# Two-layer trunk with attention, gated bidirectional recurrence and SiLU-gated feed-forward layers

A Trainium2 kernel in Tile, and a series of changes to it. Each change is traced through the code, then its result is given.

The kernel keeps the residual stream for 256 positions in four `xq` tiles and runs an attention layer, a feed-forward layer, a bidirectional gated recurrence and a second feed-forward layer over it. `chunk()` hands out weight matrices in the fixed sequence `order`, loading one ahead; `load_w` splits each into a rounded part `hi` and a remainder `lo`, and TensorE multiplies both with split activations, accumulating in four `acc` banks of PSUM. `blocks` and `project_sum` call `step()` once per contraction tile, and `step()` runs at most one due entry of `waiting`, so norm, attention and gate work is coded between projection matmuls. TensorE keeps code order, while ScalarE, VectorE, GpSimd and the DMAs are ordered by dependences on tiles and by the slot counts of each tag; `table_op` also chains the table activations in code order.

## The inputs

The reference program's inputs, by name, type and shape:

~~~text
x: float32 [1, 256, 2048]
norm_mix: float32 [2, 2048]
norm_ffn: float32 [2, 2048]
attn_w_qkv: float32 [1, 2048, 3072]
attn_q_gain: float32 [1, 128]
attn_k_gain: float32 [1, 128]
attn_w_o: float32 [1, 2048, 2048]
rnn_w_in: float32 [1, 2048, 4096]
rnn_conv_w: float32 [1, 4, 2048]
rnn_conv_b: float32 [1, 2048]
rnn_w_a: float32 [1, 2, 8, 256, 256]
rnn_b_a: float32 [1, 2, 2048]
rnn_w_i: float32 [1, 2, 8, 256, 256]
rnn_b_i: float32 [1, 2, 2048]
rnn_lambda: float32 [1, 2, 2048]
rnn_w_out: float32 [1, 2048, 2048]
ffn_w_gate: float32 [2, 2048, 5632]
ffn_w_up: float32 [2, 2048, 5632]
ffn_w_down: float32 [2, 5632, 2048]
~~~

## The kernel

This version passes the check below.

~~~python
from contextlib import ExitStack
from functools import partial
import numpy as np
import concourse.bacc as bacc
import concourse.bass as bass
import concourse.tile as tile
from concourse import mybir
from concourse._compat import with_exitstack
from concourse.bass_utils import run_bass_kernel_spmd
F32 = mybir.dt.float32
F32R = mybir.dt.float32r
AF = mybir.ActivationFunctionType
ALU = mybir.AluOpType
AX = mybir.AxisListType
P = 128
S = 256
D = 2048
KT = D // P
NQ = 16
NKV = 4
GROUP = NQ // NKV
NBLK = 8
DFF = 5632
PARTS = [16, 14, 14]
HALF = 8
COMMON = {"ss", "sq", "nv", "nr", "rsq_t", "fg", "fu"}
EPS = 1e-6
LRU_C = 8.0
GRID_W = 64
GELU_C = 0.7978845608028654
PK = {}
_o = 0
for _n, _w in (
    ("norm_mix", 32), ("norm_ffn", 32), ("conv_w", 64), ("conv_b", 16),
    ("b_a", 32), ("b_i", 32), ("lam", 32), ("gains", 4),
):
    PK[_n] = _o
    _o += _w
PKW = _o
@with_exitstack
def trunk(ctx, tc, w, out):
    nc = tc.nc
    act, dve, pool, pe, sync = nc.scalar, nc.vector, nc.gpsimd, nc.tensor, nc.sync
    cst = ctx.enter_context(tc.tile_pool(name="cst", bufs=1))
    wp = ctx.enter_context(tc.tile_pool(name="wp", bufs=3))
    xp = ctx.enter_context(tc.tile_pool(name="xp", bufs=16))
    tp = ctx.enter_context(tc.tile_pool(name="tp", bufs=2))
    scope = [tp]
    ps_a = ctx.enter_context(tc.tile_pool(name="ps_a", bufs=4, space=bass.MemoryType.PSUM))
    ps_m = ctx.enter_context(tc.tile_pool(name="ps_m", bufs=4, space=bass.MemoryType.PSUM))
    uid = [0]
    def nm(s):
        uid[0] += 1
        return f"{s}_{uid[0]}"
    def tmp(tag, shape=(P, S), dt=F32, bufs=2):
        pl = tp if tag in COMMON else scope[-1]
        return pl.tile(list(shape), dt, tag=tag, name=nm(tag), bufs=bufs)
    def load_w(src, kt, pieces=1):
        parts = []
        for a in range(0, kt, HALF):
            n = min(HALF, kt - a)
            raw = wp.tile([P, HALF, P], F32, tag="raw", name=nm("raw"), bufs=6)
            hi = wp.tile([P, HALF, P], F32R, tag="hi", name=nm("hi"), bufs=5)
            lo = wp.tile([P, HALF, P], F32R, tag="lo", name=nm("lo"), bufs=5)
            for i in range(0, n, n // pieces):
                sl = slice(i, i + n // pieces)
                sync.dma_start(out=raw[:, sl, :], in_=src[:, a + i : a + sl.stop, :])
                act.copy(hi[:, sl, :], raw[:, sl, :])
                dve.tensor_tensor(lo[:, sl, :], raw[:, sl, :], hi[:, sl, :].bitcast(F32), ALU.subtract)
            parts += [(hi[:, i, :], lo[:, i, :]) for i in range(n)]
        return parts
    order = [(w["w_qkv"][h % 24], KT) for h in range(NQ, NQ + 24)]
    order += [(w["w_o"][j], KT) for j in range(KT)]
    def ffn_order(l):
        at = np.cumsum([0] + PARTS)
        units = [[(w[f"w_{m}{l}"][i], KT) for m in ("gate", "up")] for i in range(at[-1])]
        seq = units[: at[1]]
        for p, n in enumerate(PARTS):
            more = units[at[p + 1] : at[p + 2]] if p + 1 < len(PARTS) else []
            seq += more[:1] + [[(w[f"w_down{l}_{p}"][j], n) for j in range(KT)]] + more[1:]
        return sum(seq, [])
    order += ffn_order(0)
    for b in range(NBLK):
        order += [(w["w_in"][k + 2 * b + i], KT) for k in (0, KT) for i in range(2)]
    order += [(w["w_out"][j], KT) for j in range(KT)]
    order += ffn_order(1)
    loaded = []
    taken = [0]
    def chunk(ahead=1):
        n = taken[0]
        taken[0] += 1
        while len(loaded) < min(n + 1 + ahead, len(order)):
            loaded.append(load_w(*order[len(loaded)], pieces=1 if loaded else 2))
        got, loaded[n] = loaded[n], None
        return got
    clock = [0]
    waiting = []
    def later(delay, fn):
        waiting.append((clock[0] + delay, fn))
    def step():
        clock[0] += 1
        due = [i for i, (t, _) in enumerate(waiting) if t <= clock[0]]
        if due:
            waiting.pop(due[0])[1]()
    def flush():
        while waiting:
            waiting.pop(0)[1]()
    def new_acc():
        return ps_a.tile([P, 2 * S], F32, tag="acc", name=nm("acc"))
    def blocks(acc, wt, xs, k0, k1):
        for k in range(k0, k1):
            hi, lo = wt[k]
            pe.matmul(acc, hi, xs[k], start=(k == 0), stop=False)
            pe.matmul(acc[:, S:], lo, xs[k][:, :S], start=False, stop=(k == len(wt) - 1))
            step()
    def project(wt, xs):
        acc = new_acc()
        blocks(acc, wt, xs, 0, len(wt))
        return acc
    def project_sum(wt, xs):
        acc = new_acc()[:, :S]
        for k, (hi, lo) in enumerate(wt):
            pe.matmul(acc, hi, xs[k][:, :S], start=(k == 0), stop=False)
            pe.matmul(acc, hi, xs[k][:, S:], start=False, stop=False)
            pe.matmul(acc, lo, xs[k][:, :S], start=False, stop=(k == len(wt) - 1))
            step()
        return acc
    def evac(acc, tag):
        t = tmp(tag)
        act.copy(t, acc[:, S:])
        dve.tensor_tensor(t, acc[:, :S], t, ALU.add)
        return t
    def split(dst, src):
        dve.tensor_copy(dst[:, :S], src)
        dve.tensor_tensor(dst[:, S:], src, dst[:, :S].bitcast(F32), ALU.subtract)
    xq = [cst.tile([P, 4, S], F32, tag=f"x{k}", name=f"x{k}") for k in range(KT // 4)]
    x_sb = [xq[k // 4][:, k % 4, :] for k in range(KT)]
    pk = cst.tile([P, PKW], F32, tag="pk", name="pk")
    at = ctx.enter_context(ExitStack())
    ap = at.enter_context(tc.tile_pool(name="ap", bufs=2))
    scope.append(ap)
    cn = ap.tile([P, 2 * S + 2 * P], F32, tag="cn", name="cn", bufs=1)
    ones = cst.tile([P, P], F32, tag="ones", name="ones")
    eps_t = cst.tile([P, 1], F32, tag="eps", name="eps_t")
    act.dma_start(out=pk, in_=w["pk"])
    pool.memset(ones, 1.0)
    pool.memset(eps_t, EPS)
    rope_c, rope_s = cn[:, :S], cn[:, S : 2 * S]
    ident, perm = cn[:, 2 * S : 2 * S + P], cn[:, 2 * S + P :]
    def col(name, i):
        o = PK[name] + i
        return pk[:, o : o + 1]
    class Norm:
        def __init__(self, gname, gofs):
            self.g = (gname, gofs)
            self.xs = []
            self.ss = tmp("ss", bufs=1)
        def add(self, k):
            self.scale(k)
            self.square(k, pool)
        def scale(self, k):
            g = col(self.g[0], self.g[1] + k)
            t = xp.tile([P, 2 * S], F32R, tag="xg", name=nm("xg"), bufs=16)
            act.activation(t[:, :S], x_sb[k], AF.Copy, scale=g)
            dve.scalar_tensor_tensor(t[:, S:], x_sb[k], g, t[:, :S].bitcast(F32), ALU.mult, ALU.subtract)
            self.xs.append(t)
        def square(self, k, eng):
            sq = self.ss if k == 0 else tmp("sq", bufs=4)
            if eng is act:
                act.activation(sq, x_sb[k], AF.Square)
            else:
                eng.tensor_tensor(sq, x_sb[k], x_sb[k], ALU.mult)
            if k:
                pool.tensor_tensor(self.ss, self.ss, sq, ALU.add)
        def finish_later(self):
            later(5, self.finish)
        def finish(self):
            pst = ps_m.tile([P, 2 * S], F32, tag="pm", name=nm("pm"))
            pe.matmul(pst[:, :S], ones, self.ss, start=True, stop=True)
            self.v = tmp("nv", bufs=1)
            dve.tensor_scalar(self.v, pst[:, :S], 1.0 / D, EPS, ALU.mult, ALU.add)
            self.r = rsqrt(self.v, "nr")
    def rsqrt(v, tag):
        r = tmp(tag)
        t = tmp("rsq_t")
        table_act(t, v, AF.Ln)
        table_act(r, t, AF.Exp, scale=-0.5)
        dve.tensor_tensor(t, v, r, ALU.mult)
        dve.scalar_tensor_tensor(t, t, -0.5, r, ALU.mult, ALU.mult)
        dve.scalar_tensor_tensor(r, t, 1.5, r, ALU.add, ALU.mult)
        return r
    def add_residual(j, acc, norm):
        dve.tensor_tensor(x_sb[j], x_sb[j], acc[:, :S], ALU.add)
        dve.tensor_tensor(x_sb[j], x_sb[j], acc[:, S:], ALU.add)
        if norm is not None:
            norm.add(j)
    prev = [None]
    def table_op(i):
        if prev[0] is not None:
            tc.add_manual_dep(
                i.ins, prev[0].ins.name,
                mybir.DependencyInfo(mybir.DependencyClass.NoSync, mybir.DependencyReason.DATA),
                reason="activation tables",
            )
        prev[0] = i
    def table_act(*a, **k):
        table_op(act.activation(*a, **k))
    def ln_exp_tables():
        table_op(act.preload_act_table_set("natural_log_exp_and_others"))
    ln_exp_tables()
    n0 = Norm("norm_mix", 0)
    for i in range(4):
        sync.dma_start(out=xq[i], in_=w["x"][:, 4 * i : 4 * i + 4, :])
        if i == 0:
            first = chunk(0)
    for k in range(KT):
        n0.scale(k)
    for k in range(KT):
        n0.square(k, act if k % 2 else pool)
    act.dma_start(out=cn, in_=w["cn"])
    eb = ap.tile([P, S], F32, tag="eb", name="eb", bufs=1)
    def first_rms():
        n0.finish()
        dve.tensor_scalar(eb, n0.v, EPS, None, ALU.mult)
    acc0 = project(first, n0.xs)
    later(10, first_rms)
    rope = []
    for i, sc in ((0, float(P) ** -0.5), (2, 1.0)):
        c = ap.tile([P, S], F32, tag=f"rc{i}", name=f"rc{i}", bufs=1)
        s = ap.tile([P, S], F32, tag=f"rs{i}", name=f"rs{i}", bufs=1)
        dve.tensor_scalar(c, rope_c, col("gains", i), sc, ALU.mult, ALU.mult)
        dve.tensor_scalar(s, rope_s, col("gains", i + 1), sc, ALU.mult, ALU.mult)
        rope.append((c, s))
    def head_norm_rope(acc, tabs, dst, then=None, delay=6):
        c, s = tabs
        y = evac(acc, "hy")
        sq = tmp("hsq")
        act.activation(sq, y, AF.Square)
        a = tmp("ha")
        pool.tensor_tensor(a, y, c, ALU.mult)
        def stage():
            pst = ps_m.tile([P, 2 * S], F32, tag="pm", name=nm("pm"))
            pe.matmul(pst[:, :S], ones, sq, start=True, stop=True)
            pe.matmul(pst[:, S:], perm, y, start=True, stop=True)
            v = tmp("hv")
            dve.scalar_tensor_tensor(v, pst[:, :S], 1.0 / P, eb, ALU.mult, ALU.add)
            f = rsqrt(v, "hf")
            b = tmp("hb")
            dve.tensor_tensor(b, pst[:, S:], s, ALU.mult)
            pool.tensor_tensor(a, a, b, ALU.add)
            dve.tensor_tensor(dst, a, f, ALU.mult)
            if then:
                later(14, then)
        later(delay, stage)
    kT = [ap.tile([P, S], F32, tag=f"kT{h}", name=f"kT{h}", bufs=1) for h in range(NKV)]
    vt = [ap.tile([P, 2, P], F32, tag=f"vt{h}", name=f"vt{h}", bufs=1) for h in range(NKV)]
    for h in range(NKV):
        acc = project(chunk(), n0.xs) if h else acc0
        head_norm_rope(acc, rope[1], kT[h], delay=10 if h else 14)
    def value(h, acc):
        t = evac(acc, "hy")
        dve.tensor_tensor(t, t, n0.r, ALU.mult)
        def stage():
            pst = ps_m.tile([P, 2 * S], F32, tag="pm", name=nm("pm"))
            for a in range(2):
                pe.transpose(pst[:, a * P : (a + 1) * P], t[:, a * P : (a + 1) * P], ident)
            act.copy(vt[h][:].rearrange("p a d -> p (a d)"), pst[:, :S])
        later(9, stage)
    for h in range(NKV):
        value(h, project(chunk(), n0.xs))
    def attend(h, acc, dst):
        q = tmp("hq")
        g = h // GROUP
        def scores():
            sc = ps_m.tile([P, 2, S], F32, tag="pm", name=nm("pm"))
            for a in range(2):
                pe.matmul(sc[:, a, :], q[:, a * P : (a + 1) * P], kT[g], start=True, stop=True)
            mx = tmp("mx", (P, 2))
            dve.tensor_reduce(mx, sc, AX.X, ALU.max, negate=True)
            pr = tmp("pr", (P, 2, S))
            sm = tmp("sm", (P, 2))
            for a in range(2):
                table_act(pr[:, a, :], sc[:, a, :], AF.Exp, bias=mx[:, a : a + 1], accum_out=sm[:, a : a + 1])
            rs = tmp("rs", (P, 2))
            dve.reciprocal(rs, sm)
            for a in range(2):
                dve.tensor_scalar(pr[:, a, :], pr[:, a, :], rs[:, a : a + 1], None, ALU.mult)
            def turn():
                pt = ps_m.tile([P, 2, S], F32, tag="pm", name=nm("pm"))
                for b in range(2):
                    for a in range(2):
                        pe.transpose(pt[:, b, a * P : (a + 1) * P], pr[:, a, b * P : (b + 1) * P], ident)
                pT = tmp("pT", (P, 2, S))
                act.copy(pT, pt)
                def values():
                    po = ps_m.tile([P, 2 * S], F32, tag="pm", name=nm("pm"))
                    for b in range(2):
                        pe.matmul(po[:, :S], vt[g][:, b, :], pT[:, b, :], start=(b == 0), stop=(b == 1))
                    split(dst, po[:, :S])
                later(6, values)
            later(11, turn)
        head_norm_rope(acc, rope[0], q, scores)
    def act_tile():
        return xp.tile([P, 2 * S], F32R, tag="act", name=nm("act"), bufs=18)
    o_t = [act_tile() for _ in range(NQ)]
    for h in range(NQ):
        attend(h, project(chunk(h < NQ - 1), n0.xs), o_t[h])
    nf = Norm("norm_ffn", 0)
    head = [(new_acc(), chunk(1 - j)) for j in range(2)]
    for acc, wt in head:
        blocks(acc, wt, o_t, 0, 12)
    flush()
    at.close()
    scope.pop()
    for j in range(KT):
        if j < 2:
            acc, wt = head[j]
            blocks(acc, wt, o_t, 12, KT)
        else:
            acc = project(chunk(), o_t)
        add_residual(j, acc, nf)
    nf.finish_later()
    def ffn(l, norm, nxt):
        def unit(i):
            g = evac(project(chunk(), norm.xs), "fg")
            u = evac(project(chunk(), norm.xs), "fu")
            dve.tensor_tensor(g, g, norm.r, ALU.mult)
            pool.tensor_tensor(u, u, norm.r, ALU.mult)
            table_act(g, g, AF.Silu)
            dve.tensor_tensor(g, g, u, ALU.mult)
            h = act_tile()
            split(h, g)
            return h
        bounds = np.cumsum([0] + PARTS)
        hid = [unit(i) for i in range(PARTS[0])]
        for p, n in enumerate(PARTS):
            last = p == len(PARTS) - 1
            cur = hid
            hid = [] if last else [unit(bounds[p + 1])]
            for j in range(KT):
                acc = project(chunk(), cur)
                add_residual(j, acc, nxt if last else None)
                if last and nxt is None:
                    sync.dma_start(out=out[:, j, :], in_=x_sb[j])
            if not last:
                hid += [unit(i) for i in range(bounds[p + 1] + 1, bounds[p + 2])]
        if nxt is not None:
            nxt.finish_later()
    nr = Norm("norm_mix", KT)
    ffn(0, nf, nr)
    rt = ctx.enter_context(ExitStack())
    scope.append(rt.enter_context(tc.tile_pool(name="rp", bufs=2)))
    lam = pk[:, PK["lam"] : PK["lam"] + 32]
    cs = cst.tile([P, 32], F32, tag="cs", name="cs")
    ncs = cst.tile([P, 32], F32, tag="ncs", name="ncs")
    e, s, s2, q = (tmp(f"lr{i}", (P, 32), bufs=1) for i in range(4))
    dve.tensor_scalar(s, lam, -1.0, None, ALU.mult)
    dve.tensor_tensor(e, lam, s, ALU.max)
    table_act(e, e, AF.Exp, scale=-1.0)
    dve.tensor_scalar(s2, e, 2.0, None, ALU.add)
    dve.reciprocal(s2, s2)
    dve.tensor_tensor(e, e, s2, ALU.mult)
    dve.tensor_tensor(s2, e, e, ALU.mult)
    dve.tensor_scalar(q, s2, 2.0 / 15.0, 2.0 / 13.0, ALU.mult, ALU.add)
    for d in (11, 9, 7, 5, 3, 1):
        dve.tensor_tensor(q, q, s2, ALU.mult)
        dve.tensor_scalar(q, q, 2.0 / d, None, ALU.add)
    dve.tensor_tensor(q, q, e, ALU.mult)
    dve.scalar_tensor_tensor(q, s, 0.0, q, ALU.max, ALU.add)
    dve.tensor_scalar(cs, q, LRU_C, None, ALU.mult)
    dve.tensor_scalar(ncs, q, -LRU_C, None, ALU.mult)
    def conv_branch(ct):
        acc = project_sum(chunk(), nr.xs)
        b = tmp("cb", (P, S + 4))
        pool.memset(b[:, 0:2], 0.0)
        pool.memset(b[:, S + 2 : S + 4], 0.0)
        dve.tensor_tensor(b[:, 2 : S + 2], acc, nr.r, ALU.mult)
        xc = tmp("xc", bufs=4)
        act.activation(xc, b[:, 0:S], AF.Identity, bias=col("conv_b", ct), scale=col("conv_w", ct))
        for k in range(1, 4):
            dve.scalar_tensor_tensor(xc, b[:, k : k + S], col("conv_w", KT * k + ct), xc, ALU.mult, ALU.add)
        xs = tmp("xs", (P, 2 * S), F32R, bufs=3)
        split(xs, xc)
        return xc, xs
    def gelu_branch(ct):
        acc = project_sum(chunk(), nr.xs)
        y = tmp("fg")
        dve.tensor_tensor(y, acc, nr.r, ALU.mult)
        t = tmp("fu")
        pool.tensor_tensor(t, y, y, ALU.mult)
        pool.tensor_scalar(t, t, 0.044715, 1.0, ALU.mult, ALU.add)
        pool.tensor_tensor(t, t, y, ALU.mult)
        return y, t
    def load_gates(b, i):
        raw = tmp("graw", (P, HALF, P), bufs=1)
        hi = tmp("ghi", (P, HALF, P), F32R, bufs=1)
        lo = tmp("glo", (P, HALF, P), F32R, bufs=1)
        sync.dma_start(out=raw, in_=w["w_gates"][b, :, HALF * i : HALF * i + HALF, :])
        act.copy(hi, raw)
        pool.tensor_tensor(lo, raw, hi[:].bitcast(F32), ALU.subtract)
        return hi, lo
    class Block:
        def __init__(self, b):
            self.b = b
            self.gw = {}
            self.xcs, self.ys, self.gls = [], [], []
            self.gate, self.th, self.hs = {}, {}, {}
        def load(self, i):
            self.gw[i] = load_gates(self.b, i)
        def gelu(self):
            for y, t in self.ys:
                table_act(t, t, AF.Sigmoid, scale=2.0 * GELU_C)
                gl = tmp("gl")
                pool.tensor_tensor(gl, y, t, ALU.mult)
                self.gls.append(gl)
        def gates(self, g):
            b = self.b
            hi, lo = self.gw[g // 2]
            pst = ps_m.tile([P, 2 * S], F32, tag="pm", name=nm("pm"))
            for j in range(2):
                o = pst[:, j * S : (j + 1) * S]
                for k in range(2):
                    m = 4 * (g % 2) + 2 * k + j
                    x = self.xcs[k][1]
                    pe.matmul(o, hi[:, m, :], x[:, :S], start=(k == 0), stop=False)
                    pe.matmul(o, hi[:, m, :], x[:, S:], start=False, stop=False)
                    pe.matmul(o, lo[:, m, :], x[:, :S], start=False, stop=(k == 1))
            for j in range(2):
                bias = col("b_a" if g < 2 else "b_i", (g % 2) * KT + 2 * b + j)
                sg = tmp(f"sg{g}")
                table_act(sg, pst[:, j * S : (j + 1) * S], AF.Sigmoid, bias=bias)
                if g >= 2:
                    pool.tensor_tensor(sg, sg, self.xcs[j][0], ALU.mult)
                else:
                    self.th[g, j] = tmp("th", bufs=4)
                    c = g * KT + 2 * b + j
                    table_act(self.th[g, j], sg, AF.Tanh, scale=cs[:, c : c + 1])
                self.gate[g, j] = sg
        def decay(self, d, j):
            a, th, c = self.gate[d, j], self.th[d, j], d * KT + 2 * self.b + j
            table_act(a, a, AF.Exp, scale=ncs[:, c : c + 1])
            q = tmp("aq")
            pool.tensor_tensor(q, a, a, ALU.mult)
            dve.scalar_tensor_tensor(th, q, 1.0, th, ALU.add, ALU.mult)
        def scan(self, d, j):
            a, th = self.gate[d, j], self.th[d, j]
            table_act(th, th, AF.Sqrt)
            dve.tensor_tensor(th, th, self.gate[2 + d, j], ALU.mult)
            h = tmp("h")
            if d == 0:
                dve.tensor_tensor_scan(h, a, th, 0.0, ALU.mult, ALU.add)
            else:
                dve.tensor_tensor_scan(h[:, ::-1], a[:, ::-1], th[:, ::-1], 0.0, ALU.mult, ALU.add)
            self.hs[d] = h
            if d == 1:
                h = self.hs[0]
                pool.tensor_tensor(h, h, self.hs[1], ALU.add)
                pool.tensor_tensor(h, h, self.gls[j], ALU.mult)
                split(g_t[2 * self.b + j], h)
    g_t = [act_tile() for _ in range(KT)]
    units = [(d, j) for j in range(2) for d in range(2)]
    for b in range(NBLK):
        blk = Block(b)
        blk.xcs = [conv_branch(2 * b + i) for i in range(2)]
        blk.load(0)
        blk.ys = [gelu_branch(2 * b + i) for i in range(2)]
        tight = b == NBLK - 1
        at_ = (1, 2, 4, 14, 15, 16, 16, 16, 16, 18, 19, 20, 21) if tight else (1, 2, 5, 17, 20, 22, 24, 26, 28, 33, 38, 43, 48)
        work = [blk.gelu]
        work += [partial(blk.gates, g) for g in range(4)]
        work += [partial(blk.decay, *u) for u in units]
        work += [partial(blk.scan, *u) for u in units]
        for t, fn in zip(at_, work):
            later(t, fn)
        later(at_[2], partial(blk.load, 1))
    nf = Norm("norm_ffn", KT)
    head = [(new_acc(), chunk(1 - j)) for j in range(2)]
    for acc, wt in head:
        blocks(acc, wt, g_t, 0, KT - 2)
    flush()
    rt.close()
    scope.pop()
    for j in range(KT):
        if j < 2:
            acc, wt = head[j]
            blocks(acc, wt, g_t, KT - 2, KT)
        else:
            acc = project(chunk(), g_t)
        add_residual(j, acc, nf)
    nf.finish_later()
    ffn(1, nf, None)
def _tiles(a):
    k, n = a.shape
    return np.ascontiguousarray(a.reshape(k // P, P, n // P, P).transpose(2, 1, 0, 3))
def _feat(a):
    return a.reshape(-1, P).T
def _consts():
    f = np.float32
    nf = P // 4
    freqs = f(10000.0) ** (-np.arange(nf, dtype=f) / f(nf))
    p = np.arange(P)
    t = np.arange(S)
    axis, half, fr = p // 64, (p % 64) // 32, freqs[p % 32]
    pos = np.where(axis[:, None] == 0, (t // GRID_W)[None, :], (t % GRID_W)[None, :]).astype(f)
    ang = pos * fr[:, None]
    sgn = np.where(half == 0, f(-1.0), f(1.0))[:, None]
    eye = np.eye(P, dtype=f)
    return np.ascontiguousarray(np.concatenate([np.cos(ang), np.sin(ang) * sgn, eye, eye[p ^ 32]], 1).astype(f))
def kernel(**inp):
    inp = {k: np.asarray(v) for k, v in inp.items()}
    swap = np.arange(P) ^ 32
    gq, gk = inp["attn_q_gain"][0], inp["attn_k_gain"][0]
    pk = np.concatenate(
        [
            _feat(inp["norm_mix"]), _feat(inp["norm_ffn"]), _feat(inp["rnn_conv_w"][0]),
            _feat(inp["rnn_conv_b"][0]), _feat(inp["rnn_b_a"][0]), _feat(inp["rnn_b_i"][0]),
            _feat(inp["rnn_lambda"][0]), np.stack([gq, gq[swap], gk, gk[swap]], 1),
        ],
        1,
    )
    arr = {
        "x": np.ascontiguousarray(inp["x"][0].reshape(S, KT, P).transpose(2, 1, 0)),
        "pk": np.ascontiguousarray(pk),
        "cn": _consts(),
        "w_qkv": _tiles(inp["attn_w_qkv"][0]),
        "w_o": _tiles(inp["attn_w_o"][0]),
        "w_in": _tiles(inp["rnn_w_in"][0]),
        "w_out": _tiles(inp["rnn_w_out"][0]),
    }
    gates = np.concatenate([inp["rnn_w_a"][0], inp["rnn_w_i"][0]], 0)
    gates = gates.reshape(4, NBLK, 2, P, 2, P).transpose(1, 3, 0, 2, 4, 5)
    arr["w_gates"] = np.ascontiguousarray(gates).reshape(NBLK, P, 16, P)
    for l in range(2):
        arr[f"w_gate{l}"] = _tiles(inp["ffn_w_gate"][l])
        arr[f"w_up{l}"] = _tiles(inp["ffn_w_up"][l])
        r0 = 0
        for p, n in enumerate(PARTS):
            arr[f"w_down{l}_{p}"] = _tiles(inp["ffn_w_down"][l][r0 * P : (r0 + n) * P])
            r0 += n
    nc = bacc.Bacc("TRN2", target_bir_lowering=False, num_devices=1)
    w = {n: nc.dram_tensor(f"in_{n}_dram", a.shape, F32, kind="ExternalInput").ap() for n, a in arr.items()}
    out = nc.dram_tensor("out_0_dram", (P, KT, S), F32, kind="ExternalOutput").ap()
    with tile.TileContext(nc, schedule_with_timeline_sim=True) as tc:
        with tc.manual_schedule(engines={mybir.EngineType.PE}):
            trunk(tc, w, out)
    r = run_bass_kernel_spmd(nc, [{f"in_{n}_dram": a for n, a in arr.items()}], core_ids=[0])
    got = np.asarray(r.results[0]["out_0_dram"])
    return np.ascontiguousarray(got.transpose(2, 1, 0)).reshape(1, S, D)
~~~

## The check

Each version is built for the chip and then run in the instruction-level simulator with its race detector on. The run must end, and the outputs must be finite and agree with the reference within bounds. A version can fail by a data race (a PSUM bank conflict among them), a semaphore race, a deadlock, NaN or inf, wrong values, a read of memory that it has not written, or a refusal by the build. The simulator fills memory that was never written with NaN and refuses most reads of bytes that still belong to an earlier tile. Tile gives a tile its slot at its first write; tiles of one tag take their slots in the order in which the code first writes them, while other ready work may be reordered; a deadlock over slots is found when the kernel is built.

## Change 1, to the kernel above

~~~diff
--- before.py
+++ after.py
@@ -64,6 +64,9 @@
             lo = wp.tile([P, HALF, P], F32R, tag="lo", name=nm("lo"), bufs=5)
             for i in range(0, n, n // pieces):
                 sl = slice(i, i + n // pieces)
+                if pieces > 1:
+                    k = (a + i) // 4
+                    sync.dma_start(out=xq[k], in_=w["x"][:, 4 * k : 4 * k + 4, :])
                 sync.dma_start(out=raw[:, sl, :], in_=src[:, a + i : a + sl.stop, :])
                 act.copy(hi[:, sl, :], raw[:, sl, :])
                 dve.tensor_tensor(lo[:, sl, :], raw[:, sl, :], hi[:, sl, :].bitcast(F32), ALU.subtract)
@@ -80,8 +83,10 @@
             seq += more[:1] + [[(w[f"w_down{l}_{p}"][j], n) for j in range(KT)]] + more[1:]
         return sum(seq, [])
     order += ffn_order(0)
-    for b in range(NBLK):
-        order += [(w["w_in"][k + 2 * b + i], KT) for k in (0, KT) for i in range(2)]
+    for b in range(-1, NBLK):
+        xin = range(2 * b + 2, 2 * b + 4) if b + 1 < NBLK else []
+        yin = range(KT + 2 * b, KT + 2 * b + 2) if b >= 0 else []
+        order += [(w["w_in"][c], KT) for c in (*xin, *yin)]
     order += [(w["w_out"][j], KT) for j in range(KT)]
     order += ffn_order(1)
     loaded = []
@@ -173,7 +178,7 @@
             if k:
                 pool.tensor_tensor(self.ss, self.ss, sq, ALU.add)
         def finish_later(self):
-            later(5, self.finish)
+            later(10, self.finish)
         def finish(self):
             pst = ps_m.tile([P, 2 * S], F32, tag="pm", name=nm("pm"))
             pe.matmul(pst[:, :S], ones, self.ss, start=True, stop=True)
~~~

The change loads each `xq[k]` inside the first `load_w` as well as in the existing loop, reorders the `w_in` entries of `order`, and delays `finish` to ten steps. Two things are to be checked: whether the `chunk()` calls of `conv_branch` and `gelu_branch` take the `w_in` tiles in the order in which `order` lists them, and whether both writes of each `xq[k]` precede its reads.

`conv_branch` and `gelu_branch` each call `chunk()` once, and the loop around them is unchanged: per `b` it runs `conv_branch(2 * b + i)` twice, then `gelu_branch(2 * b + i)` twice. `conv_branch(ct)` needs `w_in[ct]`; `gelu_branch(ct)` needs `w_in[16 + ct]`. The new `order` lists 0, 1, then 2, 3, 16, 17, then 4, 5, 18, 19, and ends with 30, 31. It still has 32 entries of `KT` tiles, so nothing stops. But `gelu_branch(0)` and `gelu_branch(1)` take 2 and 3, `conv_branch(2)` takes 16, and `gelu_branch(2)` takes 4. Only `conv_branch` 0 and 1 and `gelu_branch` 14 and 15 get their own matrices; 28 of 32 projections use another column block.

With `pieces=2`, `load_w` visits `a + i` = 0, 4, 8, 12 and writes `xq[0]` to `xq[3]`; the loop writes the same bytes. All eight transfers are coded before `n0.scale(0)`, so that place holds. `finish` at step 10 also precedes the first read of its `r`, which comes after at least 16 steps.

The misplaced branches pass through `g_t` and `w_out` into `x_sb`, and `out` receives wrong values.

Verdict: it gives wrong values.

Result: the version gave wrong values.

~~~text
output 0 (1, 256, 2048): relative error 1.160e+00 (under 2e-2 is asked for); farthest at (0, 31, 106): 21.77066993713379 for -44.016807556152344
~~~

## Change 2, to the kernel above

~~~diff
--- before.py
+++ after.py
@@ -256,7 +256,26 @@
     vt = [ap.tile([P, 2, P], F32, tag=f"vt{h}", name=f"vt{h}", bufs=1) for h in range(NKV)]
     for h in range(NKV):
         acc = project(chunk(), n0.xs) if h else acc0
-        head_norm_rope(acc, rope[1], kT[h], delay=10 if h else 14)
+        head_norm_rope(acc, rope[1], kT[h], delay=10 if h else 24)
+    lam = pk[:, PK["lam"] : PK["lam"] + 32]
+    cs = cst.tile([P, 32], F32, tag="cs", name="cs")
+    ncs = cst.tile([P, 32], F32, tag="ncs", name="ncs")
+    e, s, s2, q = (tmp(f"lr{i}", (P, 32), bufs=1) for i in range(4))
+    dve.tensor_scalar(s, lam, -1.0, None, ALU.mult)
+    dve.tensor_tensor(e, lam, s, ALU.max)
+    table_act(e, e, AF.Exp, scale=-1.0)
+    dve.tensor_scalar(s2, e, 2.0, None, ALU.add)
+    dve.reciprocal(s2, s2)
+    dve.tensor_tensor(e, e, s2, ALU.mult)
+    dve.tensor_tensor(s2, e, e, ALU.mult)
+    dve.tensor_scalar(q, s2, 2.0 / 15.0, 2.0 / 13.0, ALU.mult, ALU.add)
+    for d in (11, 9, 7, 5, 3, 1):
+        dve.tensor_tensor(q, q, s2, ALU.mult)
+        dve.tensor_scalar(q, q, 2.0 / d, None, ALU.add)
+    dve.tensor_tensor(q, q, e, ALU.mult)
+    dve.scalar_tensor_tensor(q, s, 0.0, q, ALU.max, ALU.add)
+    dve.tensor_scalar(cs, q, LRU_C, None, ALU.mult)
+    dve.tensor_scalar(ncs, q, -LRU_C, None, ALU.mult)
     def value(h, acc):
         t = evac(acc, "hy")
         dve.tensor_tensor(t, t, n0.r, ALU.mult)
@@ -321,15 +340,19 @@
         add_residual(j, acc, nf)
     nf.finish_later()
     def ffn(l, norm, nxt):
-        def unit(i):
+        def unit(i, last=False):
             g = evac(project(chunk(), norm.xs), "fg")
-            u = evac(project(chunk(), norm.xs), "fu")
             dve.tensor_tensor(g, g, norm.r, ALU.mult)
-            pool.tensor_tensor(u, u, norm.r, ALU.mult)
             table_act(g, g, AF.Silu)
-            dve.tensor_tensor(g, g, u, ALU.mult)
+            pool.tensor_tensor(g, g, norm.r, ALU.mult)
+            if last:
+                u = tmp("fu")
+                dve.tensor_tensor(u, project_sum(chunk(), norm.xs), g, ALU.mult)
+            else:
+                u = evac(project(chunk(), norm.xs), "fu")
+                dve.tensor_tensor(u, u, g, ALU.mult)
             h = act_tile()
-            split(h, g)
+            split(h, u)
             return h
         bounds = np.cumsum([0] + PARTS)
         hid = [unit(i) for i in range(PARTS[0])]
~~~

The change adds a computation of `cs` and `ncs` to the attention part, delays the first key head's stage, and reorders the products in `unit`, with an unused `last` path. Two things are to be checked: whether the second `cs` and `ncs` tiles can take the single slots of their tags, and whether the `hy`, `hsq` and `ha` slots outlast the longer delay.

`cst` has `bufs=1`, so both tiles tagged `cs` share one slot, and both tagged `ncs` another. The first pair is written by `dve.tensor_scalar` ahead of `value(0, ...)` and is read by nothing: only `gates` and `decay` use the names, and they run after the names are bound to the second pair. The second write, after `ffn(0, nf, nr)`, waits for one earlier VectorE write. The `lr` tiles come from `ap` first and from `rp` later.

`acc0` ends at clock 16, so the first `stage` is due at 40, and `first_rms`, due at 26, has coded `eb` by then. `hy`, `hsq` and `ha` have two slots: head 0 takes one at clock 16, head 1 the other at 32. Head 2 needs head 0's at 48, after the stage at 40 has coded their last reads; head 3 at 64 needs head 1's, read at 42.

In `unit`, `norm.r` is set at step 5 and first read after 16 steps. Silu of `g` times `r`, times `r`, times `u` is the same product. Every slot wait points at earlier code.

Verdict: it passes the check.

Result: the version passed the check.

## Change 3, on top of change 2

~~~diff
--- before.py
+++ after.py
@@ -28,6 +28,8 @@
 LRU_C = 8.0
 GRID_W = 64
 GELU_C = 0.7978845608028654
+WHEN = (20, 23, 24, 36, 39, 42, 46, 50, 54, 66, 67, 69, 71, 73)
+WHEN_LAST = (11, 13, 14, 22, 24, 27, 28, 29, 30, 33, 34, 35, 36, 37)
 PK = {}
 _o = 0
 for _n, _w in (
@@ -64,6 +66,9 @@
             lo = wp.tile([P, HALF, P], F32R, tag="lo", name=nm("lo"), bufs=5)
             for i in range(0, n, n // pieces):
                 sl = slice(i, i + n // pieces)
+                if pieces > 1:
+                    k = (a + i) // 4
+                    sync.dma_start(out=xq[k], in_=w["x"][:, 4 * k : 4 * k + 4, :])
                 sync.dma_start(out=raw[:, sl, :], in_=src[:, a + i : a + sl.stop, :])
                 act.copy(hi[:, sl, :], raw[:, sl, :])
                 dve.tensor_tensor(lo[:, sl, :], raw[:, sl, :], hi[:, sl, :].bitcast(F32), ALU.subtract)
@@ -80,8 +85,10 @@
             seq += more[:1] + [[(w[f"w_down{l}_{p}"][j], n) for j in range(KT)]] + more[1:]
         return sum(seq, [])
     order += ffn_order(0)
-    for b in range(NBLK):
-        order += [(w["w_in"][k + 2 * b + i], KT) for k in (0, KT) for i in range(2)]
+    for b in range(-1, NBLK):
+        xin = range(2 * b + 2, 2 * b + 4) if b + 1 < NBLK else []
+        yin = range(KT + 2 * b, KT + 2 * b + 2) if b >= 0 else []
+        order += [(w["w_in"][c], KT) for c in (*xin, *yin)]
     order += [(w["w_out"][j], KT) for j in range(KT)]
     order += ffn_order(1)
     loaded = []
@@ -173,7 +180,7 @@
             if k:
                 pool.tensor_tensor(self.ss, self.ss, sq, ALU.add)
         def finish_later(self):
-            later(5, self.finish)
+            later(10, self.finish)
         def finish(self):
             pst = ps_m.tile([P, 2 * S], F32, tag="pm", name=nm("pm"))
             pe.matmul(pst[:, :S], ones, self.ss, start=True, stop=True)
@@ -209,10 +216,7 @@
         table_op(act.preload_act_table_set("natural_log_exp_and_others"))
     ln_exp_tables()
     n0 = Norm("norm_mix", 0)
-    for i in range(4):
-        sync.dma_start(out=xq[i], in_=w["x"][:, 4 * i : 4 * i + 4, :])
-        if i == 0:
-            first = chunk(0)
+    first = chunk(0)
     for k in range(KT):
         n0.scale(k)
     for k in range(KT):
@@ -223,7 +227,7 @@
         n0.finish()
         dve.tensor_scalar(eb, n0.v, EPS, None, ALU.mult)
     acc0 = project(first, n0.xs)
-    later(10, first_rms)
+    later(20, first_rms)
     rope = []
     for i, sc in ((0, float(P) ** -0.5), (2, 1.0)):
         c = ap.tile([P, S], F32, tag=f"rc{i}", name=f"rc{i}", bufs=1)
@@ -361,12 +365,16 @@
             cur = hid
             hid = [] if last else [unit(bounds[p + 1])]
             for j in range(KT):
-                acc = project(chunk(), cur)
-                add_residual(j, acc, nxt if last else None)
+                if last and j == KT - 1:
+                    dve.tensor_tensor(x_sb[j], x_sb[j], project_sum(chunk(), cur), ALU.add)
+                    if nxt is not None:
+                        nxt.add(j)
+                else:
+                    add_residual(j, project(chunk(), cur), nxt if last else None)
                 if last and nxt is None:
                     sync.dma_start(out=out[:, j, :], in_=x_sb[j])
             if not last:
-                hid += [unit(i) for i in range(bounds[p + 1] + 1, bounds[p + 2])]
+                hid += [unit(i, i == DFF // P - 1) for i in range(bounds[p + 1] + 1, bounds[p + 2])]
         if nxt is not None:
             nxt.finish_later()
     nr = Norm("norm_mix", KT)
@@ -432,8 +440,9 @@
             self.gw[i] = load_gates(self.b, i)
         def gelu(self):
             for y, t in self.ys:
-                table_act(t, t, AF.Sigmoid, scale=2.0 * GELU_C)
+                table_act(t, t, AF.Tanh, scale=GELU_C)
                 gl = tmp("gl")
+                pool.tensor_scalar(t, t, 0.5, 0.5, ALU.mult, ALU.add)
                 pool.tensor_tensor(gl, y, t, ALU.mult)
                 self.gls.append(gl)
         def gates(self, g):
@@ -482,20 +491,23 @@
                 split(g_t[2 * self.b + j], h)
     g_t = [act_tile() for _ in range(KT)]
     units = [(d, j) for j in range(2) for d in range(2)]
-    for b in range(NBLK):
-        blk = Block(b)
-        blk.xcs = [conv_branch(2 * b + i) for i in range(2)]
-        blk.load(0)
-        blk.ys = [gelu_branch(2 * b + i) for i in range(2)]
-        tight = b == NBLK - 1
-        at_ = (1, 2, 4, 14, 15, 16, 16, 16, 16, 18, 19, 20, 21) if tight else (1, 2, 5, 17, 20, 22, 24, 26, 28, 33, 38, 43, 48)
-        work = [blk.gelu]
-        work += [partial(blk.gates, g) for g in range(4)]
-        work += [partial(blk.decay, *u) for u in units]
-        work += [partial(blk.scan, *u) for u in units]
-        for t, fn in zip(at_, work):
-            later(t, fn)
-        later(at_[2], partial(blk.load, 1))
+    blk = nxt = None
+    for b in range(-1, NBLK):
+        blk, nxt = nxt, Block(b + 1) if b + 1 < NBLK else None
+        if blk:
+            when = WHEN if nxt else WHEN_LAST
+            work = [partial(blk.gates, 0), partial(blk.gates, 1), partial(blk.load, 1)]
+            work += [partial(blk.gates, 2), partial(blk.gates, 3)]
+            work += [partial(blk.decay, *u) for u in units]
+            work += [blk.gelu]
+            work += [partial(blk.scan, *u) for u in units]
+            for t, fn in zip(when, work):
+                later(t, fn)
+        if nxt:
+            nxt.xcs = [conv_branch(2 * b + 2 + i) for i in range(2)]
+            later(WHEN[4] - 2 * KT if blk else 0, partial(nxt.load, 0))
+        if blk:
+            blk.ys = [gelu_branch(2 * b + i) for i in range(2)]
     nf = Norm("norm_ffn", KT)
     head = [(new_acc(), chunk(1 - j)) for j in range(2)]
     for acc, wt in head:
~~~

The change moves the `xq` loads into `load_w`, runs each block's `conv_branch` one block ahead, retimes the block's work with `WHEN`, and uses `project_sum` at two tail places. Two things are to be checked: whether the three `xs` slots can serve two overlapping blocks without a cycle of waits, and whether `blk.ys` is filled before `blk.gelu` runs.

`xs` tiles of block `n` are numbers 2n and 2n+1. In iteration `b`, tile 2b+2 is written at step 16 and displaces 2b-1, last read in iteration `b-1`. Tile 2b+3, at step 32, displaces 2b, which `gates(2)` and `gates(3)` still read at steps 36 and 39, so `split` on VectorE waits for TensorE. Up to step 39 TensorE runs `gelu_branch(2 * b)`, whose `lo` weights were coded at step 16, and gates fed by the load at 24 and older `xs` tiles. All of those inputs stand ahead of the waiting `split`, so the wait ends.

Iterations 0 to 6 last 64 steps, and `blk.gelu` is due at 66, two steps after `blk.ys` is assigned. The last lasts 32 and `gelu` is due at 33, inside `blocks`. `step()` runs no entry before its time, and `flush()` comes after both `blocks` calls, when these entries have run.

`order` lists 0, 1, then 2, 3, 16, 17, matching the new calls. `first_rms` is due at 36, the first `stage` at 40. All `xq` transfers are coded in `chunk(0)`, before `n0.scale`. `gates(3)` at 39 precedes the next `load(0)`, run at 40.

Verdict: it passes the check.

Result: the version passed the check.

## Change 4, on top of change 3

~~~diff
--- before.py
+++ after.py
@@ -28,8 +28,8 @@
 LRU_C = 8.0
 GRID_W = 64
 GELU_C = 0.7978845608028654
-WHEN = (20, 23, 24, 36, 39, 42, 46, 50, 54, 66, 67, 69, 71, 73)
-WHEN_LAST = (11, 13, 14, 22, 24, 27, 28, 29, 30, 33, 34, 35, 36, 37)
+WHEN = (20, 24, 33, 37, 42, 46, 50, 54, 66, 67, 69, 71, 73)
+WHEN_LAST = (11, 14, 20, 23, 27, 28, 29, 30, 33, 34, 35, 36, 37)
 PK = {}
 _o = 0
 for _n, _w in (
@@ -365,41 +365,18 @@
             cur = hid
             hid = [] if last else [unit(bounds[p + 1])]
             for j in range(KT):
-                if last and j == KT - 1:
-                    dve.tensor_tensor(x_sb[j], x_sb[j], project_sum(chunk(), cur), ALU.add)
-                    if nxt is not None:
-                        nxt.add(j)
-                else:
-                    add_residual(j, project(chunk(), cur), nxt if last else None)
+                acc = project(chunk(), cur)
+                add_residual(j, acc, nxt if last else None)
                 if last and nxt is None:
                     sync.dma_start(out=out[:, j, :], in_=x_sb[j])
             if not last:
-                hid += [unit(i, i == DFF // P - 1) for i in range(bounds[p + 1] + 1, bounds[p + 2])]
+                hid += [unit(i) for i in range(bounds[p + 1] + 1, bounds[p + 2])]
         if nxt is not None:
             nxt.finish_later()
     nr = Norm("norm_mix", KT)
     ffn(0, nf, nr)
     rt = ctx.enter_context(ExitStack())
     scope.append(rt.enter_context(tc.tile_pool(name="rp", bufs=2)))
-    lam = pk[:, PK["lam"] : PK["lam"] + 32]
-    cs = cst.tile([P, 32], F32, tag="cs", name="cs")
-    ncs = cst.tile([P, 32], F32, tag="ncs", name="ncs")
-    e, s, s2, q = (tmp(f"lr{i}", (P, 32), bufs=1) for i in range(4))
-    dve.tensor_scalar(s, lam, -1.0, None, ALU.mult)
-    dve.tensor_tensor(e, lam, s, ALU.max)
-    table_act(e, e, AF.Exp, scale=-1.0)
-    dve.tensor_scalar(s2, e, 2.0, None, ALU.add)
-    dve.reciprocal(s2, s2)
-    dve.tensor_tensor(e, e, s2, ALU.mult)
-    dve.tensor_tensor(s2, e, e, ALU.mult)
-    dve.tensor_scalar(q, s2, 2.0 / 15.0, 2.0 / 13.0, ALU.mult, ALU.add)
-    for d in (11, 9, 7, 5, 3, 1):
-        dve.tensor_tensor(q, q, s2, ALU.mult)
-        dve.tensor_scalar(q, q, 2.0 / d, None, ALU.add)
-    dve.tensor_tensor(q, q, e, ALU.mult)
-    dve.scalar_tensor_tensor(q, s, 0.0, q, ALU.max, ALU.add)
-    dve.tensor_scalar(cs, q, LRU_C, None, ALU.mult)
-    dve.tensor_scalar(ncs, q, -LRU_C, None, ALU.mult)
     def conv_branch(ct):
         acc = project_sum(chunk(), nr.xs)
         b = tmp("cb", (P, S + 4))
@@ -410,7 +387,7 @@
         act.activation(xc, b[:, 0:S], AF.Identity, bias=col("conv_b", ct), scale=col("conv_w", ct))
         for k in range(1, 4):
             dve.scalar_tensor_tensor(xc, b[:, k : k + S], col("conv_w", KT * k + ct), xc, ALU.mult, ALU.add)
-        xs = tmp("xs", (P, 2 * S), F32R, bufs=3)
+        xs = tmp("xs", (P, 2 * S), F32R, bufs=4)
         split(xs, xc)
         return xc, xs
     def gelu_branch(ct):
@@ -422,11 +399,11 @@
         pool.tensor_scalar(t, t, 0.044715, 1.0, ALU.mult, ALU.add)
         pool.tensor_tensor(t, t, y, ALU.mult)
         return y, t
-    def load_gates(b, i):
-        raw = tmp("graw", (P, HALF, P), bufs=1)
-        hi = tmp("ghi", (P, HALF, P), F32R, bufs=1)
-        lo = tmp("glo", (P, HALF, P), F32R, bufs=1)
-        sync.dma_start(out=raw, in_=w["w_gates"][b, :, HALF * i : HALF * i + HALF, :])
+    def load_gates(b, g):
+        raw = tmp("graw", (P, 4, P), bufs=2)
+        hi = tmp("ghi", (P, 4, P), F32R, bufs=2)
+        lo = tmp("glo", (P, 4, P), F32R, bufs=2)
+        sync.dma_start(out=raw, in_=w["w_gates"][b, :, 4 * g : 4 * g + 4, :])
         act.copy(hi, raw)
         pool.tensor_tensor(lo, raw, hi[:].bitcast(F32), ALU.subtract)
         return hi, lo
@@ -447,16 +424,18 @@
                 self.gls.append(gl)
         def gates(self, g):
             b = self.b
-            hi, lo = self.gw[g // 2]
+            hi, lo = self.gw[g]
             pst = ps_m.tile([P, 2 * S], F32, tag="pm", name=nm("pm"))
             for j in range(2):
                 o = pst[:, j * S : (j + 1) * S]
                 for k in range(2):
-                    m = 4 * (g % 2) + 2 * k + j
+                    m = 2 * k + j
                     x = self.xcs[k][1]
                     pe.matmul(o, hi[:, m, :], x[:, :S], start=(k == 0), stop=False)
                     pe.matmul(o, hi[:, m, :], x[:, S:], start=False, stop=False)
                     pe.matmul(o, lo[:, m, :], x[:, :S], start=False, stop=(k == 1))
+            if g < 2:
+                self.load(g + 2)
             for j in range(2):
                 bias = col("b_a" if g < 2 else "b_i", (g % 2) * KT + 2 * b + j)
                 sg = tmp(f"sg{g}")
@@ -496,8 +475,7 @@
         blk, nxt = nxt, Block(b + 1) if b + 1 < NBLK else None
         if blk:
             when = WHEN if nxt else WHEN_LAST
-            work = [partial(blk.gates, 0), partial(blk.gates, 1), partial(blk.load, 1)]
-            work += [partial(blk.gates, 2), partial(blk.gates, 3)]
+            work = [partial(blk.gates, g) for g in range(4)]
             work += [partial(blk.decay, *u) for u in units]
             work += [blk.gelu]
             work += [partial(blk.scan, *u) for u in units]
@@ -505,7 +483,8 @@
                 later(t, fn)
         if nxt:
             nxt.xcs = [conv_branch(2 * b + 2 + i) for i in range(2)]
-            later(WHEN[4] - 2 * KT if blk else 0, partial(nxt.load, 0))
+            for g in range(2):
+                later(WHEN[2 + g] + 1 - 2 * KT if blk else 0, partial(nxt.load, g))
         if blk:
             blk.ys = [gelu_branch(2 * b + i) for i in range(2)]
     nf = Norm("norm_ffn", KT)
~~~

The change loads gate weights per gate with two slots, gives `xs` four slots, drops the second `cs` and `ncs` computation, and returns the feed-forward tail to `project` and `add_residual`. Two things are to be checked: whether each `gates` call finds its own `gw[g]` loaded and its slots undisturbed, and whether the pools fit in SBUF with the new buffer counts.

`gates(g)` reads `self.gw[g]`. For g = 0 and 1 the entry is set by `nxt.load(g)` in the preceding iteration, due at steps 34 and 38; for block 0, at steps 1 and 2 before step 20. For g = 2 and 3 it is set by `self.load(g + 2)` inside `gates(0)` at 20 and `gates(1)` at 24, before 33 and 37; in the last block at 11 and 14, before 20 and 23. Loads therefore go 0, 1, 2, 3 per block, and with two slots each displaces the load two before, whose gate matmuls are already coded: 0 by 20, 1 by 24, 2 by 33, 3 by 37.

Per partition, `cst` takes 17.7 KiB, `wp` 64, `xp` 68 and `tp` 14. `rp` holds `xc` 4, `xs` 8, gate weights 12, `gl` 2, `sg0` to `sg3` 8, `th` 4, `aq` 2, `h` 2 and `cb` 2.0: 44.0. The sum is 207.7 KiB; the Trainium skill's page "SBUF — State Buffer" gives about 208 usable.

The tail's `add_residual` adds both halves of `acc`, the three products that `project_sum` summed. `cs` and `ncs` stay in `cst`.

Verdict: it passes the check.

Result: the version passed the check.

## Change 5, on top of change 3

~~~diff
--- before.py
+++ after.py
@@ -28,8 +28,8 @@
 LRU_C = 8.0
 GRID_W = 64
 GELU_C = 0.7978845608028654
-WHEN = (20, 23, 24, 36, 39, 42, 46, 50, 54, 66, 67, 69, 71, 73)
-WHEN_LAST = (11, 13, 14, 22, 24, 27, 28, 29, 30, 33, 34, 35, 36, 37)
+WHEN = (20, 24, 33, 37, 42, 46, 50, 54, 66, 67, 69, 71, 73)
+WHEN_LAST = (11, 14, 20, 23, 27, 28, 29, 30, 33, 34, 35, 36, 37)
 PK = {}
 _o = 0
 for _n, _w in (
@@ -381,25 +381,6 @@
     ffn(0, nf, nr)
     rt = ctx.enter_context(ExitStack())
     scope.append(rt.enter_context(tc.tile_pool(name="rp", bufs=2)))
-    lam = pk[:, PK["lam"] : PK["lam"] + 32]
-    cs = cst.tile([P, 32], F32, tag="cs", name="cs")
-    ncs = cst.tile([P, 32], F32, tag="ncs", name="ncs")
-    e, s, s2, q = (tmp(f"lr{i}", (P, 32), bufs=1) for i in range(4))
-    dve.tensor_scalar(s, lam, -1.0, None, ALU.mult)
-    dve.tensor_tensor(e, lam, s, ALU.max)
-    table_act(e, e, AF.Exp, scale=-1.0)
-    dve.tensor_scalar(s2, e, 2.0, None, ALU.add)
-    dve.reciprocal(s2, s2)
-    dve.tensor_tensor(e, e, s2, ALU.mult)
-    dve.tensor_tensor(s2, e, e, ALU.mult)
-    dve.tensor_scalar(q, s2, 2.0 / 15.0, 2.0 / 13.0, ALU.mult, ALU.add)
-    for d in (11, 9, 7, 5, 3, 1):
-        dve.tensor_tensor(q, q, s2, ALU.mult)
-        dve.tensor_scalar(q, q, 2.0 / d, None, ALU.add)
-    dve.tensor_tensor(q, q, e, ALU.mult)
-    dve.scalar_tensor_tensor(q, s, 0.0, q, ALU.max, ALU.add)
-    dve.tensor_scalar(cs, q, LRU_C, None, ALU.mult)
-    dve.tensor_scalar(ncs, q, -LRU_C, None, ALU.mult)
     def conv_branch(ct):
         acc = project_sum(chunk(), nr.xs)
         b = tmp("cb", (P, S + 4))
@@ -410,29 +391,30 @@
         act.activation(xc, b[:, 0:S], AF.Identity, bias=col("conv_b", ct), scale=col("conv_w", ct))
         for k in range(1, 4):
             dve.scalar_tensor_tensor(xc, b[:, k : k + S], col("conv_w", KT * k + ct), xc, ALU.mult, ALU.add)
-        xs = tmp("xs", (P, 2 * S), F32R, bufs=3)
+        xs = tmp("xs", (P, 2 * S), F32R, bufs=4)
         split(xs, xc)
         return xc, xs
-    def gelu_branch(ct):
+    def gelu_branch(ct, eng):
         acc = project_sum(chunk(), nr.xs)
         y = tmp("fg")
         dve.tensor_tensor(y, acc, nr.r, ALU.mult)
         t = tmp("fu")
-        pool.tensor_tensor(t, y, y, ALU.mult)
-        pool.tensor_scalar(t, t, 0.044715, 1.0, ALU.mult, ALU.add)
-        pool.tensor_tensor(t, t, y, ALU.mult)
+        eng.tensor_tensor(t, y, y, ALU.mult)
+        eng.tensor_scalar(t, t, 0.044715, 1.0, ALU.mult, ALU.add)
+        eng.tensor_tensor(t, t, y, ALU.mult)
         return y, t
-    def load_gates(b, i):
-        raw = tmp("graw", (P, HALF, P), bufs=1)
-        hi = tmp("ghi", (P, HALF, P), F32R, bufs=1)
-        lo = tmp("glo", (P, HALF, P), F32R, bufs=1)
-        sync.dma_start(out=raw, in_=w["w_gates"][b, :, HALF * i : HALF * i + HALF, :])
+    def load_gates(b, g):
+        raw = tmp("graw", (P, 4, P), bufs=2)
+        hi = tmp("ghi", (P, 4, P), F32R, bufs=2)
+        lo = tmp("glo", (P, 4, P), F32R, bufs=2)
+        sync.dma_start(out=raw, in_=w["w_gates"][b, :, 4 * g : 4 * g + 4, :])
         act.copy(hi, raw)
         pool.tensor_tensor(lo, raw, hi[:].bitcast(F32), ALU.subtract)
         return hi, lo
     class Block:
         def __init__(self, b):
             self.b = b
+            self.eng = pool if b < NBLK - 1 else dve
             self.gw = {}
             self.xcs, self.ys, self.gls = [], [], []
             self.gate, self.th, self.hs = {}, {}, {}
@@ -442,21 +424,23 @@
             for y, t in self.ys:
                 table_act(t, t, AF.Tanh, scale=GELU_C)
                 gl = tmp("gl")
-                pool.tensor_scalar(t, t, 0.5, 0.5, ALU.mult, ALU.add)
-                pool.tensor_tensor(gl, y, t, ALU.mult)
+                self.eng.tensor_scalar(t, t, 0.5, 0.5, ALU.mult, ALU.add)
+                self.eng.tensor_tensor(gl, y, t, ALU.mult)
                 self.gls.append(gl)
         def gates(self, g):
             b = self.b
-            hi, lo = self.gw[g // 2]
+            hi, lo = self.gw[g]
             pst = ps_m.tile([P, 2 * S], F32, tag="pm", name=nm("pm"))
             for j in range(2):
                 o = pst[:, j * S : (j + 1) * S]
                 for k in range(2):
-                    m = 4 * (g % 2) + 2 * k + j
+                    m = 2 * k + j
                     x = self.xcs[k][1]
                     pe.matmul(o, hi[:, m, :], x[:, :S], start=(k == 0), stop=False)
                     pe.matmul(o, hi[:, m, :], x[:, S:], start=False, stop=False)
                     pe.matmul(o, lo[:, m, :], x[:, :S], start=False, stop=(k == 1))
+            if g < 2:
+                self.load(g + 2)
             for j in range(2):
                 bias = col("b_a" if g < 2 else "b_i", (g % 2) * KT + 2 * b + j)
                 sg = tmp(f"sg{g}")
@@ -472,7 +456,7 @@
             a, th, c = self.gate[d, j], self.th[d, j], d * KT + 2 * self.b + j
             table_act(a, a, AF.Exp, scale=ncs[:, c : c + 1])
             q = tmp("aq")
-            pool.tensor_tensor(q, a, a, ALU.mult)
+            self.eng.tensor_tensor(q, a, a, ALU.mult)
             dve.scalar_tensor_tensor(th, q, 1.0, th, ALU.add, ALU.mult)
         def scan(self, d, j):
             a, th = self.gate[d, j], self.th[d, j]
@@ -486,8 +470,8 @@
             self.hs[d] = h
             if d == 1:
                 h = self.hs[0]
-                pool.tensor_tensor(h, h, self.hs[1], ALU.add)
-                pool.tensor_tensor(h, h, self.gls[j], ALU.mult)
+                self.eng.tensor_tensor(h, h, self.hs[1], ALU.add)
+                self.eng.tensor_tensor(h, h, self.gls[j], ALU.mult)
                 split(g_t[2 * self.b + j], h)
     g_t = [act_tile() for _ in range(KT)]
     units = [(d, j) for j in range(2) for d in range(2)]
@@ -496,8 +480,7 @@
         blk, nxt = nxt, Block(b + 1) if b + 1 < NBLK else None
         if blk:
             when = WHEN if nxt else WHEN_LAST
-            work = [partial(blk.gates, 0), partial(blk.gates, 1), partial(blk.load, 1)]
-            work += [partial(blk.gates, 2), partial(blk.gates, 3)]
+            work = [partial(blk.gates, g) for g in range(4)]
             work += [partial(blk.decay, *u) for u in units]
             work += [blk.gelu]
             work += [partial(blk.scan, *u) for u in units]
@@ -505,9 +488,10 @@
                 later(t, fn)
         if nxt:
             nxt.xcs = [conv_branch(2 * b + 2 + i) for i in range(2)]
-            later(WHEN[4] - 2 * KT if blk else 0, partial(nxt.load, 0))
+            for g in range(2):
+                later(WHEN[2 + g] + 1 - 2 * KT if blk else 0, partial(nxt.load, g))
         if blk:
-            blk.ys = [gelu_branch(2 * b + i) for i in range(2)]
+            blk.ys = [gelu_branch(2 * b + i, blk.eng) for i in range(2)]
     nf = Norm("norm_ffn", KT)
     head = [(new_acc(), chunk(1 - j)) for j in range(2)]
     for acc, wt in head:
~~~

The change loads gate weights per gate with two slots, gives `xs` four slots, drops the second `cs` and `ncs` computation, and moves most of the last block's elementwise work from `pool` to `dve`. Two things are to be checked: whether the last block's `dve` work can proceed without a cycle of waits, and whether each `load` follows the `gates` call that frees its `ghi` and `glo` slots.

`self.eng` is `dve` only for `b = 7`, whose loop iteration has 32 steps. Its `fg` and `fu` tiles displace block 6's, last read in that block's `gelu` at step 2; its `gl` tiles displace ones last read in block 6's scans at 5 and 9; each `aq` is read within its own `decay`. The Tanh on ScalarE needs `t` and the preceding table operation, both coded before it. From step 33 TensorE runs `blocks(acc, wt, g_t, 0, KT - 2)`, which reads `g_t[0]` to `g_t[13]`, the last split at step 9, and two `w_out` chunks whose `lo` subtractions are coded before step 33. The last block's `gelu` and scans, at 33 to 37, are coded behind those. No wait points at later code.

`gates(0)` at 20 is followed by load 2 into load 0's slots, `gates(1)` at 24 by load 3 into load 1's. `gates(2)` at 33 precedes `nxt.load(0)` at 34, and `gates(3)` at 37 precedes `nxt.load(1)` at 38. In the last block gates 0 and 1 run at 11 and 14, each loading after its matmuls.

`cs` and `ncs` sit in `cst`, open to the end, written once.

Verdict: it passes the check.

Result: the version passed the check.

## Change 6, on top of change 3

~~~diff
--- before.py
+++ after.py
@@ -381,25 +381,6 @@
     ffn(0, nf, nr)
     rt = ctx.enter_context(ExitStack())
     scope.append(rt.enter_context(tc.tile_pool(name="rp", bufs=2)))
-    lam = pk[:, PK["lam"] : PK["lam"] + 32]
-    cs = cst.tile([P, 32], F32, tag="cs", name="cs")
-    ncs = cst.tile([P, 32], F32, tag="ncs", name="ncs")
-    e, s, s2, q = (tmp(f"lr{i}", (P, 32), bufs=1) for i in range(4))
-    dve.tensor_scalar(s, lam, -1.0, None, ALU.mult)
-    dve.tensor_tensor(e, lam, s, ALU.max)
-    table_act(e, e, AF.Exp, scale=-1.0)
-    dve.tensor_scalar(s2, e, 2.0, None, ALU.add)
-    dve.reciprocal(s2, s2)
-    dve.tensor_tensor(e, e, s2, ALU.mult)
-    dve.tensor_tensor(s2, e, e, ALU.mult)
-    dve.tensor_scalar(q, s2, 2.0 / 15.0, 2.0 / 13.0, ALU.mult, ALU.add)
-    for d in (11, 9, 7, 5, 3, 1):
-        dve.tensor_tensor(q, q, s2, ALU.mult)
-        dve.tensor_scalar(q, q, 2.0 / d, None, ALU.add)
-    dve.tensor_tensor(q, q, e, ALU.mult)
-    dve.scalar_tensor_tensor(q, s, 0.0, q, ALU.max, ALU.add)
-    dve.tensor_scalar(cs, q, LRU_C, None, ALU.mult)
-    dve.tensor_scalar(ncs, q, -LRU_C, None, ALU.mult)
     def conv_branch(ct):
         acc = project_sum(chunk(), nr.xs)
         b = tmp("cb", (P, S + 4))
@@ -410,7 +391,7 @@
         act.activation(xc, b[:, 0:S], AF.Identity, bias=col("conv_b", ct), scale=col("conv_w", ct))
         for k in range(1, 4):
             dve.scalar_tensor_tensor(xc, b[:, k : k + S], col("conv_w", KT * k + ct), xc, ALU.mult, ALU.add)
-        xs = tmp("xs", (P, 2 * S), F32R, bufs=3)
+        xs = tmp("xs", (P, 2 * S), F32R, bufs=4)
         split(xs, xc)
         return xc, xs
     def gelu_branch(ct):
~~~

The change drops the second computation of `cs` and `ncs` and raises the `xs` tag from three slots to four. Two things are to be checked: whether the `rp` pool with the added `xs` slot fits beside the other SBUF pools, and whether the `cs` and `ncs` tiles written during attention still hold their values when `gates` and `decay` read them.

`rp` is opened after `at.close()` has released `ap`, so it shares SBUF with `cst`, `wp`, `xp` and `tp`. Per partition `cst` takes 17.7 KiB (16 of them `xq`), `wp` 24+20+20 = 64, `xp` 32+36 = 68, and `tp` 14 tiles of 1 KiB: 163.7. `rp` now has `xc` 4, `xs` 4·2 = 8, `graw`, `ghi` and `glo` 12, `gl` 2, `sg0` to `sg3` 8, `th` 4, `aq` 2, `h` 2 and two `cb` of 1040 bytes: 44.0, the four `lr` tiles being gone. The total of 207.7 KiB stays under the 208 or so that the Trainium skill's page "SBUF — State Buffer" calls usable.

`cs` and `ncs` are tiles of `cst`, which stays open until `ctx` ends. Their tags now have one tile each, written once by `dve.tensor_scalar` before `value(0, ...)`. `gates` and `decay` read the enclosing names, with columns up to 16+15 = 31 of 32, and no other line writes them.

Four `xs` slots hold two blocks, so each new tile displaces one last read at step 39 of the preceding iteration.

Verdict: it passes the check.

Result: the version passed the check.

## Change 7, on top of change 3

~~~diff
--- before.py
+++ after.py
@@ -374,32 +374,13 @@
                 if last and nxt is None:
                     sync.dma_start(out=out[:, j, :], in_=x_sb[j])
             if not last:
-                hid += [unit(i, i == DFF // P - 1) for i in range(bounds[p + 1] + 1, bounds[p + 2])]
+                hid += [unit(i) for i in range(bounds[p + 1] + 1, bounds[p + 2])]
         if nxt is not None:
             nxt.finish_later()
     nr = Norm("norm_mix", KT)
     ffn(0, nf, nr)
     rt = ctx.enter_context(ExitStack())
     scope.append(rt.enter_context(tc.tile_pool(name="rp", bufs=2)))
-    lam = pk[:, PK["lam"] : PK["lam"] + 32]
-    cs = cst.tile([P, 32], F32, tag="cs", name="cs")
-    ncs = cst.tile([P, 32], F32, tag="ncs", name="ncs")
-    e, s, s2, q = (tmp(f"lr{i}", (P, 32), bufs=1) for i in range(4))
-    dve.tensor_scalar(s, lam, -1.0, None, ALU.mult)
-    dve.tensor_tensor(e, lam, s, ALU.max)
-    table_act(e, e, AF.Exp, scale=-1.0)
-    dve.tensor_scalar(s2, e, 2.0, None, ALU.add)
-    dve.reciprocal(s2, s2)
-    dve.tensor_tensor(e, e, s2, ALU.mult)
-    dve.tensor_tensor(s2, e, e, ALU.mult)
-    dve.tensor_scalar(q, s2, 2.0 / 15.0, 2.0 / 13.0, ALU.mult, ALU.add)
-    for d in (11, 9, 7, 5, 3, 1):
-        dve.tensor_tensor(q, q, s2, ALU.mult)
-        dve.tensor_scalar(q, q, 2.0 / d, None, ALU.add)
-    dve.tensor_tensor(q, q, e, ALU.mult)
-    dve.scalar_tensor_tensor(q, s, 0.0, q, ALU.max, ALU.add)
-    dve.tensor_scalar(cs, q, LRU_C, None, ALU.mult)
-    dve.tensor_scalar(ncs, q, -LRU_C, None, ALU.mult)
     def conv_branch(ct):
         acc = project_sum(chunk(), nr.xs)
         b = tmp("cb", (P, S + 4))
@@ -410,7 +391,7 @@
         act.activation(xc, b[:, 0:S], AF.Identity, bias=col("conv_b", ct), scale=col("conv_w", ct))
         for k in range(1, 4):
             dve.scalar_tensor_tensor(xc, b[:, k : k + S], col("conv_w", KT * k + ct), xc, ALU.mult, ALU.add)
-        xs = tmp("xs", (P, 2 * S), F32R, bufs=3)
+        xs = tmp("xs", (P, 2 * S), F32R, bufs=4)
         split(xs, xc)
         return xc, xs
     def gelu_branch(ct):
~~~

The change drops the second computation of `cs` and `ncs`, gives `xs` four slots, and makes the last `unit` use `evac` like the others. Two things are to be checked: whether `Block` reads `cs` and `ncs` from tiles that outlive the closing of `ap`, and whether the last `unit` gets its `acc` and `fu` slots without a cycle of waits.

`cs` and `ncs` are allocated from `cst`, entered on `ctx` and closed only when the kernel ends. `at.close()` closes `ap`, which holds the scratch tiles `lr0` to `lr3`; the last reads among them are by the two `dve.tensor_scalar` lines that write `cs` and `ncs`. With the second computation gone, each tag has one tile, and `gates` and `decay` find it through the enclosing names.

Unit 43 now runs `evac(project(chunk(), norm.xs), "fu")`. `acc` has four slots, and each unit takes two, so the accumulator of its `u` displaces that of unit 41, read by `act.copy` and `dve.tensor_tensor` in an `evac` coded two units earlier. `fu` has two slots, so its tile displaces unit 41's, last read in that unit's `split(h, u)`. Both waits point at earlier code. `evac` adds the halves of `acc`, the three products that `project_sum` put into one half.

`xs` tiles 2b+2 and 2b+3 displace 2b-2 and 2b-1, whose last `gates` matmuls ran at step 39 of the preceding iteration, before the new `split` lines at 16 and 32.

Verdict: it passes the check.

Result: the version passed the check.

## Change 8, on top of change 3

~~~diff
--- before.py
+++ after.py
@@ -180,7 +180,7 @@
             if k:
                 pool.tensor_tensor(self.ss, self.ss, sq, ALU.add)
         def finish_later(self):
-            later(10, self.finish)
+            later(5, self.finish)
         def finish(self):
             pst = ps_m.tile([P, 2 * S], F32, tag="pm", name=nm("pm"))
             pe.matmul(pst[:, :S], ones, self.ss, start=True, stop=True)
@@ -381,25 +381,6 @@
     ffn(0, nf, nr)
     rt = ctx.enter_context(ExitStack())
     scope.append(rt.enter_context(tc.tile_pool(name="rp", bufs=2)))
-    lam = pk[:, PK["lam"] : PK["lam"] + 32]
-    cs = cst.tile([P, 32], F32, tag="cs", name="cs")
-    ncs = cst.tile([P, 32], F32, tag="ncs", name="ncs")
-    e, s, s2, q = (tmp(f"lr{i}", (P, 32), bufs=1) for i in range(4))
-    dve.tensor_scalar(s, lam, -1.0, None, ALU.mult)
-    dve.tensor_tensor(e, lam, s, ALU.max)
-    table_act(e, e, AF.Exp, scale=-1.0)
-    dve.tensor_scalar(s2, e, 2.0, None, ALU.add)
-    dve.reciprocal(s2, s2)
-    dve.tensor_tensor(e, e, s2, ALU.mult)
-    dve.tensor_tensor(s2, e, e, ALU.mult)
-    dve.tensor_scalar(q, s2, 2.0 / 15.0, 2.0 / 13.0, ALU.mult, ALU.add)
-    for d in (11, 9, 7, 5, 3, 1):
-        dve.tensor_tensor(q, q, s2, ALU.mult)
-        dve.tensor_scalar(q, q, 2.0 / d, None, ALU.add)
-    dve.tensor_tensor(q, q, e, ALU.mult)
-    dve.scalar_tensor_tensor(q, s, 0.0, q, ALU.max, ALU.add)
-    dve.tensor_scalar(cs, q, LRU_C, None, ALU.mult)
-    dve.tensor_scalar(ncs, q, -LRU_C, None, ALU.mult)
     def conv_branch(ct):
         acc = project_sum(chunk(), nr.xs)
         b = tmp("cb", (P, S + 4))
@@ -410,7 +391,7 @@
         act.activation(xc, b[:, 0:S], AF.Identity, bias=col("conv_b", ct), scale=col("conv_w", ct))
         for k in range(1, 4):
             dve.scalar_tensor_tensor(xc, b[:, k : k + S], col("conv_w", KT * k + ct), xc, ALU.mult, ALU.add)
-        xs = tmp("xs", (P, 2 * S), F32R, bufs=3)
+        xs = tmp("xs", (P, 2 * S), F32R, bufs=4)
         split(xs, xc)
         return xc, xs
     def gelu_branch(ct):
~~~

The change shortens the delay in `finish_later` from ten steps to five, drops the second computation of `cs` and `ncs`, and gives `xs` four slots. Two things are to be checked: whether the matmul in `finish` can wait for the last sum into `ss` without a cycle of waits, and whether the `rp` pool with the added `xs` slot fits in SBUF.

`finish` now runs at step 5 of the first projection after each `finish_later`, and `waiting` is otherwise empty there. Its matmul of `ones` and `self.ss` needs the last `pool.tensor_tensor(self.ss, self.ss, sq, ALU.add)`, which needs `x_sb[15]`, which needs the accumulation for `j = 15`, already issued on TensorE. The steps before it read `xs[0]` to `xs[4]`, scaled earlier still. TensorE waits, but GpSimd and VectorE need only TensorE work ahead of that matmul, so no circle forms. `self.r` is coded at step 5 and first read after 16 steps, in `unit` or `conv_branch`.

Per partition `cst`, `wp`, `xp` and `tp` take 17.7 + 64 + 68 + 14 = 163.7 KiB. `rp` takes `xc` 4, `xs` 8, gate weights 12, `gl` 2, the `sg` tags 8, `th` 4, `aq` 2, `h` 2 and `cb` 2.0, which is 44.0. The sum of 207.7 fits the 208 or so that the Trainium skill's page "SBUF — State Buffer" states.

`cs` and `ncs`, written once in the attention part, live in `cst`, which stays open.

Verdict: it passes the check.

Result: the version passed the check.
